# Feed-forward phase: constant setup, scratch-slot rotation and placement of the first block's transposes around the weight-stationary gate/up path

A Trainium2 kernel in Tile, reviewed for correctness before it was run.

## The reference

~~~python
import jax, jax.numpy as jnp
from jax import lax
import numpy as np
D_MODEL = 1024
BATCH = 1
SEQ = 256
DEPTH = 2
HEAD_DIM = 64
ATTN_Q_HEADS = 8
ATTN_KV_HEADS = 2
WINDOW = 128
SGU_GROUPS = 4
SGU_GROUP_DIM = 64
SGU_CHUNK = 128
GLA_HEADS = 4
GLA_KEY_DIM = 64
GLA_VALUE_DIM = 64
GLA_GATE_RANK = 16
GLA_TAU = 16.0
GLA_CHUNK = 64
D_FF = 2816
RMS_EPS = 1e-6
NEG_INF = -1e30
ATTN_Q_W = ATTN_Q_HEADS * HEAD_DIM
ATTN_KV_W = ATTN_KV_HEADS * HEAD_DIM
SGU_W = SGU_GROUPS * SGU_GROUP_DIM
GLA_QK_W = GLA_HEADS * GLA_KEY_DIM
GLA_V_W = GLA_HEADS * GLA_VALUE_DIM
MIX_W = ATTN_Q_W + SGU_W + GLA_V_W
IN_SPLITS = (ATTN_Q_W, ATTN_KV_W, ATTN_KV_W, SGU_W, SGU_W,
             GLA_QK_W, GLA_QK_W, GLA_V_W, GLA_V_W, GLA_GATE_RANK)
IN_W = ATTN_Q_W + 2 * ATTN_KV_W + 2 * SGU_W + 2 * GLA_QK_W + 2 * GLA_V_W + GLA_GATE_RANK
kernel_name = "hymba_style_swa_sgu_gla_macaron"
def rms_norm(x, g):
    xf = x.astype(jnp.float32)
    y = xf * lax.rsqrt(jnp.mean(xf * xf, axis=-1, keepdims=True) + RMS_EPS)
    return (y * g.astype(jnp.float32)).astype(x.dtype)
def swiglu_ffn(h, w_gate, w_up, w_down):
    return (jax.nn.silu(h @ w_gate) * (h @ w_up)) @ w_down
def split_columns(p):
    outs, start = [], 0
    for size in IN_SPLITS:
        outs.append(p[..., start:start + size])
        start += size
    return outs
def sliding_window_sink_attention(q, k, v, sinks):
    B, T, H, Dh = q.shape
    Hkv = k.shape[2]
    G = H // Hkv
    nb = T // WINDOW
    qb = q.astype(jnp.float32).reshape(B, nb, WINDOW, Hkv, G, Dh)
    def banded(t):
        cur = t.astype(jnp.float32).reshape(B, nb, WINDOW, Hkv, Dh)
        prev = jnp.pad(cur, ((0, 0), (1, 0), (0, 0), (0, 0), (0, 0)))[:, :-1]
        return jnp.concatenate([prev, cur], axis=2)
    kb, vb = banded(k), banded(v)
    scores = jnp.einsum('bnqhgd,bnkhd->bnhgqk', qb, kb) * (Dh ** -0.5)
    qi = jnp.arange(WINDOW)[:, None]
    kj = jnp.arange(2 * WINDOW)[None, :]
    rel = qi + WINDOW - kj
    band = (rel >= 0) & (rel < WINDOW)
    blk = jnp.arange(nb)[:, None, None]
    mask = band[None] & ((blk > 0) | (kj[None] >= WINDOW))
    scores = jnp.where(mask[None, :, None, None], scores, NEG_INF)
    sink = jnp.broadcast_to(sinks.astype(jnp.float32).reshape(1, 1, Hkv, G, 1, 1),
                            scores.shape[:-1] + (1,))
    probs = jax.nn.softmax(jnp.concatenate([scores, sink], axis=-1), axis=-1)[..., :-1]
    out = jnp.einsum('bnhgqk,bnkhd->bnqhgd', probs, vb)
    return out.reshape(B, T, H * Dh).astype(v.dtype)
def chunked_spatial_gating(u, v, v_norm, w_s, b_s):
    B, T, _ = u.shape
    nc = T // SGU_CHUNK
    vg = v.reshape(B, T, SGU_GROUPS, SGU_GROUP_DIM)
    vn = rms_norm(vg, v_norm.reshape(SGU_GROUPS, SGU_GROUP_DIM))
    vc = vn.reshape(B, nc, SGU_CHUNK, SGU_GROUPS, SGU_GROUP_DIM).astype(jnp.float32)
    w_causal = jnp.tril(w_s.astype(jnp.float32))
    s = jnp.einsum('gts,bnsgc->bntgc', w_causal, vc) + b_s.astype(jnp.float32).T[None, None, :, :, None]
    return (u.astype(jnp.float32) * s.reshape(B, T, SGU_W)).astype(u.dtype)
def gated_linear_attention(q, k, v, g_log, gate, out_norm):
    B, T, H, dk = q.shape
    dv = v.shape[-1]
    N = T // GLA_CHUNK
    C = GLA_CHUNK
    def chunk(t):
        return t.astype(jnp.float32).reshape(B, N, C, H, t.shape[-1]).transpose(0, 3, 1, 2, 4)
    qc = chunk(q) * (dk ** -0.5)
    kc, vc, gc = chunk(k), chunk(v), chunk(g_log)
    b = jnp.cumsum(gc, axis=-2)
    b_last = b[..., -1:, :]
    q_dec = qc * jnp.exp(b)
    k_intra = kc * jnp.exp(-b)
    k_state = kc * jnp.exp(b_last - b)
    causal = jnp.tril(jnp.ones((C, C), dtype=bool))
    attn = jnp.where(causal, jnp.einsum('bhncd,bhnsd->bhncs', q_dec, k_intra), 0.0)
    o_intra = jnp.einsum('bhncs,bhnse->bhnce', attn, vc)
    delta = jnp.einsum('bhncd,bhnce->bhnde', k_state, vc)
    decay = jnp.exp(b_last[..., 0, :])
    def step(S, inp):
        dec, dlt = inp
        return dec[..., None] * S + dlt, S
    S0 = jnp.zeros((B, H, dk, dv), jnp.float32)
    _, S_prev = lax.scan(step, S0, (decay.transpose(2, 0, 1, 3), delta.transpose(2, 0, 1, 3, 4)))
    S_prev = S_prev.transpose(1, 2, 0, 3, 4)
    o_inter = jnp.einsum('bhncd,bhnde->bhnce', q_dec, S_prev)
    o = (o_intra + o_inter).transpose(0, 2, 3, 1, 4).reshape(B, T, H, dv)
    o = rms_norm(o, out_norm) * jax.nn.silu(gate.astype(jnp.float32))
    return o.reshape(B, T, H * dv).astype(v.dtype)
def setup_inputs(seed: int = 0) -> dict:
    key = jax.random.key(seed)
    ks = jax.random.split(key, 24)
    f32 = jnp.float32
    def nrm(k, shape, scale):
        return jax.random.normal(k, shape, f32) * scale
    def gain(k, shape):
        return 1.0 + 0.02 * jax.random.normal(k, shape, f32)
    L, D, F = DEPTH, D_MODEL, D_FF
    return {
        "x": nrm(ks[0], (BATCH, SEQ, D), 1.0),
        "ffn1_norm": gain(ks[1], (L, D)),
        "ffn1_w_gate": nrm(ks[2], (L, D, F), D ** -0.5),
        "ffn1_w_up": nrm(ks[3], (L, D, F), D ** -0.5),
        "ffn1_w_down": nrm(ks[4], (L, F, D), F ** -0.5),
        "mix_norm": gain(ks[5], (L, D)),
        "w_in": nrm(ks[6], (L, D, IN_W), D ** -0.5),
        "attn_q_norm": gain(ks[7], (L, HEAD_DIM)),
        "attn_k_norm": gain(ks[8], (L, HEAD_DIM)),
        "attn_sinks": nrm(ks[9], (L, ATTN_Q_HEADS), 1.0),
        "sgu_v_norm": gain(ks[10], (L, SGU_W)),
        "sgu_w": nrm(ks[11], (L, SGU_GROUPS, SGU_CHUNK, SGU_CHUNK), SGU_CHUNK ** -0.5),
        "sgu_b": 1.0 + 0.1 * jax.random.normal(ks[12], (L, SGU_GROUPS, SGU_CHUNK), f32),
        "gla_w_gate_up": nrm(ks[13], (L, GLA_GATE_RANK, GLA_QK_W), GLA_GATE_RANK ** -0.5),
        "gla_b_gate": nrm(ks[14], (L, GLA_QK_W), 0.1),
        "gla_out_norm": gain(ks[15], (L, GLA_VALUE_DIM)),
        "w_out": nrm(ks[16], (L, MIX_W, D), MIX_W ** -0.5),
        "ffn2_norm": gain(ks[17], (L, D)),
        "ffn2_w_gate": nrm(ks[18], (L, D, F), D ** -0.5),
        "ffn2_w_up": nrm(ks[19], (L, D, F), D ** -0.5),
        "ffn2_w_down": nrm(ks[20], (L, F, D), F ** -0.5),
    }
def reference(x, ffn1_norm, ffn1_w_gate, ffn1_w_up, ffn1_w_down, mix_norm, w_in,
              attn_q_norm, attn_k_norm, attn_sinks, sgu_v_norm, sgu_w, sgu_b,
              gla_w_gate_up, gla_b_gate, gla_out_norm, w_out,
              ffn2_norm, ffn2_w_gate, ffn2_w_up, ffn2_w_down):
    B, T, _ = x.shape
    for l in range(DEPTH):
        x = x + 0.5 * swiglu_ffn(rms_norm(x, ffn1_norm[l]), ffn1_w_gate[l], ffn1_w_up[l], ffn1_w_down[l])
        h = rms_norm(x, mix_norm[l])
        p = h @ w_in[l]
        a_q, a_k, a_v, s_u, s_v, c_q, c_k, c_v, c_g, c_lr = split_columns(p)
        a_q = rms_norm(a_q.reshape(B, T, ATTN_Q_HEADS, HEAD_DIM), attn_q_norm[l])
        a_k = rms_norm(a_k.reshape(B, T, ATTN_KV_HEADS, HEAD_DIM), attn_k_norm[l])
        a_v = a_v.reshape(B, T, ATTN_KV_HEADS, HEAD_DIM)
        out_a = sliding_window_sink_attention(a_q, a_k, a_v, attn_sinks[l])
        out_b = chunked_spatial_gating(jax.nn.gelu(s_u), jax.nn.gelu(s_v),
                                       sgu_v_norm[l], sgu_w[l], sgu_b[l])
        gate_logits = (c_lr @ gla_w_gate_up[l] + gla_b_gate[l]).astype(jnp.float32)
        g_log = jax.nn.log_sigmoid(gate_logits) / GLA_TAU
        out_c = gated_linear_attention(
            c_q.reshape(B, T, GLA_HEADS, GLA_KEY_DIM),
            c_k.reshape(B, T, GLA_HEADS, GLA_KEY_DIM),
            c_v.reshape(B, T, GLA_HEADS, GLA_VALUE_DIM),
            g_log.reshape(B, T, GLA_HEADS, GLA_KEY_DIM),
            c_g.reshape(B, T, GLA_HEADS, GLA_VALUE_DIM),
            gla_out_norm[l])
        mixed = jnp.concatenate([out_a, out_b.astype(out_a.dtype), out_c.astype(out_a.dtype)], axis=-1)
        x = x + (mixed @ w_out[l]).astype(x.dtype)
        x = x + 0.5 * swiglu_ffn(rms_norm(x, ffn2_norm[l]), ffn2_w_gate[l], ffn2_w_up[l], ffn2_w_down[l])
    return x
_drawn_inputs = setup_inputs
def setup_inputs(seed=0):
    import zlib
    import numpy as np
    out = dict(_drawn_inputs(seed))
    spreads = {}
    factors = {'ffn1_norm': 4.033,
     'attn_q_norm': 8.0,
     'attn_k_norm': 8.0,
     'sgu_v_norm': 38.275,
     'gla_b_gate': 3.666,
     'gla_out_norm': 30.55,
     'ffn2_norm': 5.451,
     'attn_sinks': 8.0,
     'sgu_b': 5.538}
    for name, (base, spread) in spreads.items():
        noise = np.random.default_rng([zlib.crc32(name.encode()), seed]).standard_normal(out[name].shape)
        drawn = base * np.exp(spread * noise) if base else spread * noise
        out[name] = __import__('jax').numpy.asarray(drawn.astype(out[name].dtype))
    for name, factor in factors.items():
        out[name] = (out[name] * factor).astype(out[name].dtype)
    return out
~~~

## The kernel before

This version read memory that it had not written, or went out of bounds:

~~~text
RuntimeError: Attempt to read data for sbuf tensor ones_80 (id: 17) accessed memory that's uninitialized
~~~

~~~python
from contextlib import ExitStack
import concourse.bass as bass
import concourse.tile as tile
from concourse import mybir
from concourse.masks import make_identity
from concourse._compat import with_exitstack
F32 = mybir.dt.float32
F32R = mybir.dt.float32r
BF16 = mybir.dt.bfloat16
U32 = mybir.dt.uint32
AF = mybir.ActivationFunctionType
ALU = mybir.AluOpType
AX = mybir.AxisListType
ENG = mybir.EngineType
P = 128
D = 1024
KC = D // P
DFF = 2816
FB = 256
NJ = DFF // FB
L = 2
EPS = 1e-6
NEG = -1e30
W_IN = (512, 272, 512, 512, 512)
UW = 1024
RAW_BUFS = 4
HL_BUFS = 10
class Op:
    __slots__ = ("eng", "cost", "call", "deps", "succ", "rank", "bulk", "index", "end", "left", "ready")
    def __init__(self, eng, cost, call, bulk, index):
        self.eng, self.cost, self.call, self.bulk, self.index = eng, cost, call, bulk, index
        self.deps, self.succ, self.rank, self.end, self.ready = set(), [], 0.0, 0.0, 0.0
class Plan:
    LAT = 0.15
    SLACK = 0.5
    DMA_LAT = 2.0
    def __init__(self, nc):
        self.nc = nc
        self.ops = []
        self.hist = {}
        self.psum = set()
        self.last_bulk = None
    def _region(self, ap):
        t = ap.tensor.name
        dims = [tuple(x) for x in ap.ap]
        row, parts = dims[0]
        first, off = divmod(ap.offset, row)
        size = 2 if ap.dtype == BF16 else 4
        pm = 0
        for q in range(first // 32, (first + parts - 1) // 32 + 1):
            pm |= 1 << q
        if t in self.psum:
            return t, pm, 1
        spans = [(off, 1)]
        for step, n in sorted(dims[1:], key=lambda d: d[0]):
            if step == 0 or n == 1:
                continue
            out = []
            for a, w in spans:
                if step <= w:
                    out.append((a, w + step * (n - 1)))
                else:
                    out.extend((a + i * step, w) for i in range(n))
            spans = out
        fm = 0
        for a, w in spans:
            a, b = a * size // 32, ((a + w) * size - 1) // 32
            fm |= ((1 << (b - a + 1)) - 1) << a
        return t, pm, fm
    def add(self, eng, cost, call, writes, reads, bulk=False, after=()):
        op = Op(eng, cost, call, bulk, len(self.ops))
        for ap, w in [(a, True) for a in writes] + [(a, False) for a in reads]:
            t, pm, fm = self._region(ap)
            bank = t in self.psum
            kept = []
            for entry in self.hist.get(t, ()):
                o, p2, f2, w2 = entry
                hit = pm & p2 and fm & f2
                if o is not op and ((hit and (w or w2)) or (bank and o.eng != eng)):
                    op.deps.add(o)
                if not (w and o is not op and hit and p2 & ~pm == 0 and f2 & ~fm == 0):
                    kept.append(entry)
            kept.append((op, pm, fm, w))
            self.hist[t] = kept
        op.deps.update(after)
        if bulk:
            if self.last_bulk is not None:
                op.deps.add(self.last_bulk)
            self.last_bulk = op
        self.ops.append(op)
        return op
    def _space(self, *aps):
        return any(a.tensor.name in self.psum for a in aps)
    def mm(self, out, lhsT, rhs, start=True, stop=True, bulk=False):
        n = rhs.free_size()
        cost = n / 2400.0 + 0.012 if lhsT.dtype == F32R else 4 * n / 2400.0 + 0.005
        return self.add("PE", cost, lambda: self.nc.tensor.matmul(out, lhsT, rhs, start=start, stop=stop),
                        [out], [lhsT, rhs], bulk)
    def turn(self, out, in_, ident):
        return self.add("PE", 0.056 if in_.dtype == F32R else 0.109, lambda: self.nc.tensor.transpose(out=out, in_=in_, identity=ident),
                        [out], [in_, ident])
    def act(self, out, in_, func=AF.Copy, scale=1.0, bias=0.0, accum=None, extra=0.0, after=()):
        cost = ((61 if self._space(in_) else 112) + out.free_size()) / 1200.0 + extra
        reads, writes, kw = [in_], [out], {}
        for name, v in (("scale", scale), ("bias", bias)):
            if not isinstance(v, float):
                reads.append(v)
                cost += 0.093
        if accum is not None:
            writes.append(accum)
            kw["accum_out"] = accum
            cost += 0.093
        if func != AF.Copy:
            kw["bias"] = bias
        if func == AF.Copy and isinstance(scale, float) and scale == 1.0:
            call = lambda: self.nc.scalar.copy(out=out, in_=in_)
        else:
            call = lambda: self.nc.scalar.activation(out=out, in_=in_, func=func, scale=scale, **kw)
        return self.add("ACT", cost, call, writes, reads, after=after)
    def vec(self, name, after=(), **kw):
        aps = {k: v for k, v in kw.items() if hasattr(v, "tensor")}
        writes = [v for k, v in aps.items() if k in ("out", "accum_out")]
        reads = [v for k, v in aps.items() if k not in ("out", "accum_out")]
        n = max(v.free_size() for v in aps.values())
        psum = self._space(*aps.values())
        if name in ("tensor_scalar", "tensor_copy") and not psum:
            n //= 2
        cost = ((62 if psum else 66) + n) / 960.0
        cost += 0.063 * any(k.startswith("scalar") for k in aps)
        return self.add("DVE", cost, lambda: getattr(self.nc.vector, name)(**kw), writes, reads, after=after)
    def power(self, out, in0, in1):
        return self.add("POOL", 0.3 + 0.165 * out.free_size(),
                        lambda: self.nc.gpsimd.tensor_tensor(out=out, in0=in0, in1=in1, op=ALU.pow), [out], [in0, in1])
    def pool(self, cost, call, writes, reads=()):
        return self.add("POOL", cost, call, writes, reads)
    def load(self, out, in_):
        nbytes = out.free_size() * out.partition_size() * 4
        return self.add("DMA", max(0.1, nbytes / 360e3), lambda: self.nc.sync.dma_start(out=out, in_=in_), [out], [])
    def load_small(self, out, in_):
        return self.add("ACT", 0.1, lambda: self.nc.scalar.dma_start(out=out, in_=in_), [out], [])
    def store(self, out, in_, queue):
        eng, dma = (("DMA", self.nc.sync), ("ACT", self.nc.scalar))[queue]
        return self.add(eng, 0.1, lambda: dma.dma_start(out=out, in_=in_), [], [in_])
    def _lat(self, a, b):
        if a.eng == "DMA":
            return self.DMA_LAT + (self.SLACK if b.eng == "PE" else 0.0)
        if a.eng == b.eng:
            return 0.0 if a.eng == "PE" else 0.05
        return self.LAT + (self.SLACK if b.eng == "PE" else 0.0)
    def issue(self):
        for op in self.ops:
            op.left = len(op.deps)
            for d in op.deps:
                d.succ.append(op)
        for op in reversed(self.ops):
            op.rank = op.cost + max((self._lat(op, s) + s.rank for s in op.succ), default=0.0)
        engines = ("PE", "ACT", "DVE", "POOL", "DMA")
        free = dict.fromkeys(engines, 0.0)
        waiting = {e: [] for e in engines}
        for op in self.ops:
            if op.left == 0:
                waiting[op.eng].append(op)
        todo = len(self.ops)
        while todo:
            best = None
            for e in engines:
                if not waiting[e]:
                    continue
                t = max(free[e], min(o.ready for o in waiting[e]))
                if best is None or t < best[0]:
                    best = (t, e)
            t, e = best
            op = max((o for o in waiting[e] if o.ready <= t), key=lambda o: (not o.bulk, o.rank, -o.index))
            waiting[e].remove(op)
            op.call()
            free[e] = op.end = t + op.cost
            todo -= 1
            for s in op.succ:
                s.ready = max(s.ready, op.end + self._lat(op, s))
                s.left -= 1
                if s.left == 0:
                    waiting[s.eng].append(s)
        self.total = max(free.values())
@with_exitstack
def hybrid_trunk(ctx: ExitStack, tc: tile.TileContext, x_in, norms, w_gu1, w_d1, w_in, w_out,
                 w_gu2, w_d2, pcol, prow, sgu_wT, gla_wg, out):
    nc = tc.nc
    pl = Plan(nc)
    sb = ctx.enter_context(tc.tile_pool(name="sb", bufs=1))
    ps = ctx.enter_context(tc.tile_pool(name="ps", bufs=1, space=bass.MemoryType.PSUM))
    def tile_(name, *shape, dtype=F32, rows=P):
        return sb.tile([rows] + list(shape), dtype, tag=name, name=name)
    class Ring:
        def __init__(self, name, n, *shape, dtype=F32):
            self.tiles = [tile_(f"{name}{i}", *shape, dtype=dtype) for i in range(n)]
            self.i = -1
        def __call__(self):
            self.i += 1
            return self.tiles[self.i % len(self.tiles)]
    banks = {}
    for name in ("acc0", "acc1", "acc2", "acc3", "gu0", "gu1", "tr0", "tr1"):
        banks[name] = ps.tile([P, 512], F32, tag=name, name=name)
        pl.psum.add(banks[name].tensor.name)
    turns = {"gu": 0, "tr": 0}
    wide_turn = [0]
    def bank(kind):
        if kind == "wide":
            wide_turn[0] += 1
            return banks[("gu0", "tr0", "gu1", "tr1")[wide_turn[0] % 4]]
        if kind in turns:
            turns[kind] ^= 1
            return banks[f"{kind}{turns[kind]}"]
        return banks[kind]
    def cut(ap, pattern, **kw):
        return ap.rearrange(pattern, **kw)
    def spread(ap, shape):
        return ap.unsqueeze(len(ap.shape)).broadcast_to(shape)
    ident, ident_r = tile_("ident", P), tile_("ident_r", P, dtype=F32R)
    mhalf = tile_("mhalf", 8)
    amask = tile_("amask", 2, P)
    tri, upp, bdm = tile_("tri", P), tile_("upp", P), tile_("bdm", P)
    gcol = tile_("gcol", 3 * L, KC)
    xt = [tile_(f"x{t}", D) for t in range(2)]
    hx = tile_("hx", KC, 2, 2 * P, dtype=F32R)
    hT = [[hx[:, :, i, t * P:(t + 1) * P] for i in range(2)] for t in range(2)]
    ones, R = tile_("ones", P), tile_("R", 2 * P)
    mix_a = [tile_(f"ma{i}", 2, 4, P, dtype=F32R) for i in range(2)]
    mix_b = [cut(hT[1][i], "p (t c) q -> p t c q", t=2) for i in range(2)]
    q_hl = tile_("q_hl", 8, 2, 64, dtype=F32R)
    a_third = [cut(cut(q_hl[:, 4 * i:4 * i + 4], "p h a d -> p (h a d)"), "p (t f q) -> p t f q", t=2, f=2)
               for i in range(2)]
    uv = tile_("uv", 2, 512)
    vn = uv[:, :, 256:512]
    E = [cut(cut(uv, "p t c -> p (t c)"), "p (h k q) -> p h k q", h=8, k=1), tile_("e1", 8, 2, P)]
    flat = cut(E[1], "p h k q -> p (h k q)")
    acts = [flat[:, i * FB:(i + 1) * FB] for i in range(4)]
    gates_ = [flat[:, (4 + i) * FB:(5 + i) * FB] for i in range(2)]
    zs = [flat[:, i * 512:(i + 1) * 512] for i in range(4)]
    hg = Ring("hg", 2, 4, P)
    junk = cut(E[0], "p h k q -> p (h k q)").bitcast(BF16)[:, 0:D]
    raws = Ring("raw", RAW_BUFS, UW)
    his, los = Ring("wh", HL_BUFS, UW, dtype=F32R), Ring("wl", HL_BUFS, UW, dtype=F32R)
    rings = {}
    def small(name, n, depth=4):
        if name not in rings:
            rings[name] = Ring(name, depth, n)
        return rings[name]()
    col, row = tile_("col", 6), tile_("row", 328)
    sinks, og, vg = row[:, 0:8], row[:, 8:72], row[:, 72:328]
    wg = tile_("wg", 256, rows=17)
    wsT = tile_("wsT", 4, P)
    kT = [tile_(f"kT{i}", 2, 2, P, dtype=F32R) for i in range(2)]
    kgain = tile_("kgain", 1)
    lrT = tile_("lrT", 2, P, rows=17)
    v_pad = tile_("v_pad", 2, 2, 4, 64)
    kst = tile_("kst", 3, 256)
    attnT = tile_("attnT", 2, 2, 2, P)
    qn_ring = Ring("qn", 1, 8, 64)
    va = [tile_(f"va{t}", P) for t in range(2)]
    lr = [tile_(f"lr{t}", 16) for t in range(2)]
    kn = [tile_(f"kn{t}", 2, 2, 64) for t in range(2)]
    glog = tile_("glog", 2, 256)
    ep, em = tile_("ep", 2, 2, P), tile_("em", 2, 2, P)
    dec = tile_("dec", 2, 2, 2)
    qk = [tile_(f"qk{t}", 512) for t in range(2)]
    cg = tile_("cg", 2, 256)
    S = tile_("S", 3, 2, P)
    t2 = Ring("t2", 3, 512)
    class Unit:
        def __init__(self, src, width):
            self.src, self.width, self.h = src, width, None
        def split(self):
            w = self.width
            raw, self.h, self.l = raws(), his(), los()
            pl.load(raw[:, :w], self.src)
            pl.act(self.h[:, :w], raw[:, :w])
            for a, b in ((0, w // 2), (w // 2, w)):
                pl.vec("tensor_tensor", out=self.l[:, a:b], in0=raw[:, a:b], in1=self.h[:, a:b].bitcast(F32),
                       op=ALU.subtract)
    def units_of(src, width, n):
        return [Unit(src[:, i * width:(i + 1) * width], width) for i in range(n)]
    def ready(units):
        for u in units:
            if u.h is None:
                u.split()
    g = nc.gpsimd
    def select(t, pattern, base, mult, cmp, fill):
        pl.pool(0.3, lambda: g.affine_select(out=t, in_=t, pattern=pattern, base=base, channel_multiplier=mult,
                                             compare_op=cmp, fill=fill), [t], [t])
    def fill(t, v):
        pl.pool(0.1 + t.free_size() / 1100.0, lambda: g.memset(t, v), [t])
    pl.pool(0.5, lambda: make_identity(nc, ident), [ident])
    pl.vec("tensor_copy", out=ident_r, in_=ident)
    fill(mhalf, -0.5)
    pl.load_small(gcol, norms)
    for t in range(2):
        for n in range(2):
            s = slice(n * 512, (n + 1) * 512)
            pl.load(xt[t][:, s], x_in[t * P:(t + 1) * P, s])
    def constants():
        fill(ones, 1.0)
        fill(lrT, 1.0)
        for t in (v_pad, kst, attnT, amask, bdm):
            fill(t, 0.0)
        select(amask[:, 0, :], [[1, P]], 0, -1, ALU.is_gt, NEG)
        select(amask[:, 1, :], [[-1, P]], 0, 1, ALU.is_ge, NEG)
        fill(tri, 1.0 / 16.0)
        fill(tri[0:64, 64:128], 0.0)
        select(tri, [[1, P]], 0, -1, ALU.is_ge, 0.0)
        fill(upp, 1.0 / 16.0)
        fill(upp[64:128, 0:64], 0.0)
        select(upp, [[-1, P]], 0, 1, ALU.is_gt, 0.0)
        fill(bdm[0:64, 0:64], 1.0)
        fill(bdm[64:128, 64:128], 1.0)
    rstd = [None, None]
    last_silu = [None]
    def rsqrt_mean(name, n, ssum, scale):
        v = small("v" + name, n)
        pl.vec("tensor_scalar", out=v, in0=ssum, scalar1=scale, scalar2=EPS, op0=ALU.mult, op1=ALU.add)
        r = small("r" + name, n)
        pl.power(r, v, mhalf[:, :n])
        return r
    def split_psum(hi, lo, src):
        pl.act(hi, src)
        pl.vec("tensor_tensor", out=lo, in0=src, in1=hi.bitcast(F32), op=ALU.subtract)
    def mm3(dst, ah, al, wh, wl, start, stop):
        for i, (lhs, rhs) in enumerate(((ah, wh), (ah, wl), (al, wh))):
            pl.mm(dst, lhs, rhs, start=start and i == 0, stop=stop and i == 2, bulk=True)
    def residual(t, acc, scale, step):
        for c in range(0, D, step):
            s = slice(c, c + step)
            pl.vec("scalar_tensor_tensor", out=xt[t][:, s], in0=acc[c // 512][:, c % 512:c % 512 + step],
                   scalar=scale, in1=xt[t][:, s], op0=ALU.mult, op1=ALU.add)
    def norm(t, i):
        hi, lo = hT[t]
        for n in range(2):
            s = slice(4 * n, 4 * n + 4)
            tr = cut(bank("tr"), "p (k q) -> p k q", k=4)
            for k in range(4):
                pl.turn(tr[:, k, :], xt[t][:, (4 * n + k) * P:(4 * n + k + 1) * P], ident)
            h = hg()
            pl.vec("tensor_tensor", out=h, in0=tr, in1=spread(gcol[:, i, s], [P, 4, P]), op=ALU.mult)
            pl.act(hi[:, s, :], h)
            pl.vec("tensor_tensor", out=lo[:, s, :], in0=h, in1=hi[:, s, :].bitcast(F32), op=ALU.subtract)
        ss = small("ss1", 1)
        pl.act(junk, xt[t], AF.Square, accum=ss)
        rstd[t] = rsqrt_mean("n", 1, ss, 1.0 / D)
    def ffn_phase(l, gu, dn):
        acc = [[banks["acc0"], banks["acc1"]], [banks["acc2"], banks["acc3"]]]
        g_units = [units_of(gu[l, j], UW, 4) for j in range(NJ)]
        z_turn = [0]
        d_units = [units_of(dn[l, j], UW, 2) for j in range(NJ)]
        act_tiles = {}
        aT = [[cut(mix_a[i][:, s], "p (t f) q -> p t f q", t=2) for i in range(2)] for s in range(2)] + [a_third]
        def gate_up(j, t):
            o = bank("gu")
            hi, lo = hT[t]
            for kc in range(KC):
                u = g_units[j][kc // 2]
                s = slice((kc % 2) * 512, (kc % 2) * 512 + 512)
                mm3(o, hi[:, kc, :], lo[:, kc, :], u.h[:, s], u.l[:, s], kc == 0, kc == KC - 1)
            sg, a = gates_[t], acts[2 * (j % 2) + t]
            pl.act(sg, o[:, 0:FB], AF.Silu, scale=rstd[t], extra=1.283 if j == 0 and t == 0 else 0.0)
            last_silu[0] = pl.ops[-1]
            pl.vec("scalar_tensor_tensor", out=a, in0=o[:, FB:2 * FB], scalar=rstd[t], in1=sg,
                   op0=ALU.mult, op1=ALU.mult)
            act_tiles[j, t] = a
        def row_scale():
            b = bank("tr")
            d = hg()
            for t in range(2):
                pl.vec("tensor_scalar", out=d[:, t, :], in0=ident, scalar1=rstd[t], scalar2=None, op0=ALU.mult)
                pl.mm(b[:, t * P:(t + 1) * P], ones, d[:, t, :])
            pl.act(R, b[:, 0:2 * P])
        def gate_up_turned(j, b):
            z = zs[z_turn[0] % 4]
            z_turn[0] += 1
            for i in range(2):
                u, o = g_units[j][2 * b + i], bank("wide")
                for kc in range(KC):
                    c = slice(kc * P, (kc + 1) * P)
                    pl.mm(o, u.h[:, c], hx[:, kc], start=kc == 0, stop=False, bulk=True)
                    pl.mm(o[:, 256:512], u.l[:, c], hx[:, kc, 0, :], start=False, stop=kc == KC - 1, bulk=True)
                pl.act(z[:, i * 256:(i + 1) * 256], o[:, 256:512])
                pl.vec("tensor_tensor", out=z[:, i * 256:(i + 1) * 256], in0=o[:, 0:256],
                       in1=z[:, i * 256:(i + 1) * 256], op=ALU.add)
            z2 = cut(z, "p (i q) -> p i q", i=2)
            pl.vec("tensor_tensor", out=z2, in0=z2, in1=R.unsqueeze(1).broadcast_to([P, 2, 256]), op=ALU.mult)
            pl.act(z[:, 0:256], z[:, 0:256], AF.Silu)
            last_silu[0] = pl.ops[-1]
            a = z[:, 256:512]
            pl.vec("tensor_tensor", out=a, in0=a, in1=z[:, 0:256], op=ALU.mult)
            hi, lo = (x[:, :, b, :] for x in aT[j % 3])
            split_psum(hi, lo, cut(a, "p (t q) -> p t q", t=2))
        def turn_act(j):
            tr = cut(bank("tr"), "p (t f q) -> p t f q", t=2, f=2)
            for t in range(2):
                for f in range(2):
                    pl.turn(tr[:, t, f, :], act_tiles[j, t][:, f * P:(f + 1) * P], ident)
            split_psum(aT[j % 3][0], aT[j % 3][1], tr)
        def down(j, t):
            hi, lo = aT[j % 3]
            for f, n in ((0, 0), (1, 0), (0, 1), (1, 1)):
                u = d_units[j][f]
                s = slice(n * 512, (n + 1) * 512)
                mm3(acc[t][n], hi[:, t, f, :], lo[:, t, f, :], u.h[:, s], u.l[:, s],
                    j == 0 and f == 0, j == NJ - 1 and f == 1)
        ready(g_units[0])
        gate_up(0, 0)
        gate_up(0, 1)
        row_scale()
        for j in range(1, NJ):
            ready(g_units[j])
            gate_up_turned(j, 0)
            if j == 1:
                turn_act(0)
            gate_up_turned(j, 1)
            ready(d_units[j - 1])
            down(j - 1, 0)
            if j < NJ - 2:
                down(j - 1, 1)
            elif j == NJ - 1:
                down(j - 2, 1)
        ready(d_units[NJ - 1])
        def finish_a():
            down(NJ - 1, 0)
            return acc[0]
        def finish_b():
            down(NJ - 2, 1)
            down(NJ - 1, 1)
            return acc[1]
        return finish_a, finish_b, 0.5
    def mix_phase(l):
        pl.load(col, pcol[l])
        pl.load(row, prow[l].partition_broadcast(P))
        pl.vec("tensor_tensor", out=kgain, in0=col[:, 0:1], in1=col[:, 1:2], op=ALU.mult)
        pl.load(wg, gla_wg[l])
        pl.load(wsT, sgu_wT[l])
        select(wsT, [[0, 4], [1, P]], 0, -1, ALU.is_ge, 0.0)
        off, i_units = 0, []
        for n in W_IN:
            us = []
            for s in (2, 2, 2, 2) if n == 512 else (3, 3, 2):
                us.append((Unit(w_in[l, :, off:off + s * n], s * n), s))
                off += s * n
            i_units.append(us)
        o_units = units_of(w_out[l], D, KC)
        def proj(i, t, name):
            n = W_IN[i]
            ready([u for u, _ in i_units[i]])
            o = banks[name]
            hi, lo = hT[t]
            kc = 0
            for u, s in i_units[i]:
                for q in range(s):
                    c = slice(q * n, (q + 1) * n)
                    mm3(o[:, :n], hi[:, kc, :], lo[:, kc, :], u.h[:, c], u.l[:, c], kc == 0, kc == KC - 1)
                    kc += 1
            return o
        def group_rs(src, n, scale=1.0):
            sq = cut(t2()[:, :n * 64], "p (g c) -> p g c", c=64)
            pl.act(sq, src, AF.Square, scale=scale)
            ssum = small(f"ss{n}", n)
            pl.vec("tensor_reduce", out=ssum, in_=sq, axis=AX.X, op=ALU.add)
            return rsqrt_mean(f"g{n}", n, ssum, 1.0 / 64)
        def queries(t, o):
            o = cut(o, "p (h d) -> p h d", d=64)
            r = group_rs(o, 8, rstd[t])
            rr = small("rr8", 8)
            pl.vec("tensor_scalar", out=rr, in0=r, scalar1=rstd[t], scalar2=None, op0=ALU.mult)
            qn = qn_ring()
            pl.vec("tensor_tensor", out=qn, in0=o, in1=spread(rr, [P, 8, 64]), op=ALU.mult)
            pl.act(q_hl[:, :, 0, :], qn)
            pl.vec("tensor_tensor", out=q_hl[:, :, 1, :], in0=qn, in1=q_hl[:, :, 0, :].bitcast(F32), op=ALU.subtract)
            for i in range(2):
                b = bank("tr")
                tr = cut(b.bitcast(F32R), "p (c q) -> p c q", c=4)
                for c in range(4):
                    pl.turn(tr[:, c, :], cut(q_hl[:, 4 * i + c], "p a d -> p (a d)"), ident_r)
                dst, src = mix_a[i][:, t], cut(b, "p (c q) -> p c q", c=4)
                if i == 0:
                    pl.act(dst, src)
                else:
                    pl.vec("tensor_copy", out=dst, in_=src)
        def keys_values(t, o):
            pl.vec("tensor_scalar", out=lr[t], in0=o[:, 256:272], scalar1=rstd[t], scalar2=None, op0=ALU.mult)
            ko = cut(o[:, 0:128], "p (h d) -> p h d", d=64)
            r = group_rs(ko, 2, rstd[t])
            rr = small("rr2", 2)
            pl.vec("tensor_scalar", out=rr, in0=r, scalar1=rstd[t], scalar2=None, op0=ALU.mult)
            pl.vec("tensor_tensor", out=kn[t], in0=ko.unsqueeze(2).broadcast_to([P, 2, 2, 64]),
                   in1=rr.unsqueeze(2).unsqueeze(3).broadcast_to([P, 2, 2, 64]), op=ALU.mult)
            pl.act(va[t], o[:, 128:256], scale=rstd[t])
            tr = cut(bank("tr"), "p (c q) -> p c q", c=4)
            pl.turn(tr[0:16, 2, :], lr[t], ident)
            for g in range(2):
                pl.turn(tr[:, g, :], cut(kn[t][:, g], "p a d -> p (a d)"), ident)
            pl.vec("tensor_copy", out=lrT[0:16, t, :], in_=tr[0:16, 2, :])
            pl.act(kT[0][:, :, t, :], tr[:, 0:2, :], scale=kgain)
            pl.vec("scalar_tensor_tensor", out=kT[1][:, :, t, :], in0=tr[:, 0:2, :], scalar=kgain,
                   in1=kT[0][:, :, t, :].bitcast(F32), op0=ALU.mult, op1=ALU.subtract)
        def decay():
            z = cut(bank("gu"), "p (t c) -> p t c", t=2)
            for t in range(2):
                pl.mm(z[:, t, :], lrT[:, t, :], wg)
            a = cut(t2(), "p (t c) -> p t c", t=2)
            load = pl.add("ACT", 1.283, lambda: nc.scalar.preload_act_table_set("natural_log_exp_and_others"),
                          [], [], after=[last_silu[0]])
            pl.act(a, z, AF.Abs, after=[load])
            pl.act(a, a, AF.Exp, scale=-1.0)
            pl.act(a, a, AF.Ln, bias=1.0)
            pl.vec("scalar_tensor_tensor", out=glog, in0=z, scalar=0.0, in1=a, op0=ALU.min, op1=ALU.subtract)
            bT = cut(bank("gu"), "p (t r c) -> p t r c", t=2, r=2)
            for t in range(2):
                for p in range(2):
                    pl.mm(bT[:, t, p, :], glog[:, t, p * P:(p + 1) * P], tri)
            pl.act(ep, bT, AF.Exp)
            pl.act(em, bT, AF.Exp, scale=-1.0)
            bl = cut(bank("gu"), "p (t c) -> p t c", t=2)
            for t in range(2):
                pl.mm(bl[:, t, :], upp, glog[:, t, :])
            pl.act(kst[0:64, 0:3:2, :], bl[0:64], AF.Exp)
            pl.act(kst[64:128, 1, :], bl[64:128, 0], AF.Exp)
            pl.vec("tensor_copy", out=dec, in_=ep[:, :, :, 63::64])
        def gla_qk(t, o):
            pl.act(qk[t], o, scale=rstd[t])
            tr = cut(bank("tr"), "p (c q) -> p c q", c=4)
            for c in range(4):
                pl.turn(tr[:, c, :], qk[t][:, c * P:(c + 1) * P], ident)
            pl.vec("scalar_tensor_tensor", out=ep[:, t], in0=tr[:, 0:2, :], scalar=0.125, in1=ep[:, t],
                   op0=ALU.mult, op1=ALU.mult)
            pl.vec("tensor_tensor", out=em[:, t], in0=tr[:, 2:4, :], in1=em[:, t], op=ALU.mult)
            for c in range(2 - t):
                s = slice(64 * c, 64 * c + 64)
                n = 2 * t + c
                pl.vec("tensor_tensor", out=kst[s, n, :], in0=qk[t][s, 256:512], in1=kst[s, n, :], op=ALU.mult)
        def gla_scores():
            for par in range(2):
                s = slice(64 * par, 64 * par + 64)
                sc = cut(bank("gu"), "p (c q) -> p c q", c=4)
                for t in range(2):
                    for p in range(2):
                        pl.mm(sc[:, 2 * t + p, :], em[s, t, p, :], ep[s, t, p, :])
                dst = cut(attnT[:, par], "p t r c -> p (t r) c")
                mask = tri.bitcast(U32).unsqueeze(1).broadcast_to([P, 4, P])
                pl.add("DVE", 0.6, lambda dst=dst, mask=mask, sc=sc: nc.vector.copy_predicated(dst, mask, sc),
                       [dst], [mask, sc])
        def gla_vg(t, o):
            pl.act(v_pad[:, t, :, 0:4:3, :], cut(o[:, 0:256], "p (r a e) -> p r a e", r=2, a=2), scale=rstd[t])
            pl.vec("tensor_scalar", out=cg[:, t, :], in0=o[:, 256:512], scalar1=rstd[t], scalar2=None, op0=ALU.mult)
        def gla_state():
            d0 = cut(bank("gu"), "p (c r e) -> p c r e", c=2, r=2)
            for c in range(2):
                for p in range(2):
                    pl.mm(d0[:, c, p, :], kst[:, c, p * P:(p + 1) * P], v_pad[:, 0, p, 0:4:3, :])
            pl.vec("tensor_tensor", out=cut(S[:, 0:2], "p c r e -> p (c r) e"), in0=cut(d0, "p c r e -> p (c r) e"),
                   in1=bdm.unsqueeze(1).broadcast_to([P, 4, P]), op=ALU.mult)
            d1 = cut(bank("gu")[:, 0:256], "p (r e) -> p r e", r=2)
            for p in range(2):
                pl.mm(d1[:, p, :], kst[:, 2, p * P:(p + 1) * P], v_pad[:, 1, p, 0:4:3, :])
            pl.vec("tensor_tensor", out=S[:, 2], in0=d1, in1=bdm.unsqueeze(1).broadcast_to([P, 2, P]), op=ALU.mult)
            for n in (1, 2):
                for p in range(2):
                    pl.vec("scalar_tensor_tensor", out=S[:, n, p, :], in0=S[:, n - 1, p, :],
                           scalar=dec[:, n // 2, p, n % 2:n % 2 + 1], in1=S[:, n, p, :], op0=ALU.mult, op1=ALU.add)
        def gla_out():
            o = cut(bank("gu"), "p (t r e) -> p t r e", t=2, r=2)
            for t in range(2):
                for p in range(2):
                    for par in range(2):
                        if par == 1:
                            for c in range(2):
                                n = 2 * t + c
                                if n > 0:
                                    s = slice(64 * c, 64 * c + 64)
                                    pl.mm(o[s, t, p, :], ep[:, t, p, s], S[:, n - 1, p, :], start=False, stop=False)
                        pl.mm(o[:, t, p, :], attnT[:, par, t, p, :], v_pad[:, t, p, 2 * par:2 * par + 2, :],
                              start=par == 0, stop=par == 1)
            o8 = cut(o, "p t r (a e) -> p (t r a) e", a=2)
            r = group_rs(o8, 8)
            on = qn_ring()
            pl.vec("tensor_tensor", out=on, in0=o8, in1=spread(r, [P, 8, 64]), op=ALU.mult)
            return on
        def out_gate(after):
            th = cut(t2(), "p (t c) -> p t c", t=2)
            pl.act(th, cg, AF.Tanh, scale=0.5, after=after)
            pl.vec("scalar_tensor_tensor", out=cg, in0=th, scalar=1.0, in1=cg, op0=ALU.add, op1=ALU.mult)
            c8 = cut(cg, "p t (h e) -> p (t h) e", e=64)
            pl.vec("scalar_tensor_tensor", out=c8, in0=c8, scalar=0.5,
                   in1=og.unsqueeze(1).broadcast_to([P, 8, 64]), op0=ALU.mult, op1=ALU.mult)
        def gla_turn(on):
            pl.vec("tensor_tensor", out=on, in0=on, in1=cut(cg, "p t (h e) -> p (t h) e", e=64), op=ALU.mult)
            tr = cut(bank("tr"), "p (t r q) -> p t r q", t=2, r=2)
            for t in range(2):
                for p in range(2):
                    pl.turn(tr[:, t, p, :], on[:, 4 * t + 2 * p:4 * t + 2 * p + 2, :], ident)
            split_psum(mix_b[0][:, :, 0:2, :], mix_b[1][:, :, 0:2, :], tr)
        def scores(t):
            km = slice(0, 2) if t else slice(1, 2)
            mx = small("mx", 8, 2)
            for b in range(4):
                sc = cut(bank("gu"), "p (h k q) -> p h k q", h=2, k=2)
                for g in range(2):
                    h = 2 * b + g
                    q = mix_a[h // 4][:, t, h % 4, :]
                    for i in range(2):
                        pl.mm(sc[:, g], q, kT[i][:, g] if t else kT[i][:, :, 0, :], start=i == 0, stop=i == 1)
                for g in range(2):
                    h = 2 * b + g
                    pl.vec("tensor_tensor_reduce", out=E[t][:, h], in0=sc[:, g] if t else sc[:, g, g:g + 1],
                           in1=amask[:, km, :], scale=1.0, scalar=-3.0e38, op0=ALU.add, op1=ALU.max,
                           accum_out=mx[:, h:h + 1])
            return mx
        def softmax(t, mx):
            m, nm, es, sm, ri = (small(x, 8, 2) for x in ("m", "nm", "es", "sm", "ri"))
            pl.vec("scalar_tensor_tensor", out=m, in0=mx, scalar=0.125, in1=sinks, op0=ALU.mult, op1=ALU.max)
            pl.vec("tensor_scalar", out=nm, in0=m, scalar1=-1.0, scalar2=None, op0=ALU.mult)
            pl.vec("tensor_tensor", out=es, in0=sinks, in1=m, op=ALU.subtract)
            pl.act(es, es, AF.Exp)
            for h in range(8):
                pl.act(E[t][:, h], E[t][:, h], AF.Exp, scale=0.125, bias=nm[:, h:h + 1], accum=sm[:, h:h + 1])
            last = pl.ops[-1]
            pl.vec("tensor_tensor", out=sm, in0=sm, in1=es, op=ALU.add)
            pl.vec("reciprocal", out=ri, in_=sm)
            for h in range(8):
                pl.vec("tensor_scalar", out=E[t][:, h], in0=E[t][:, h], scalar1=ri[:, h:h + 1], scalar2=None,
                       op0=ALU.mult)
            return last
        def values(t):
            av = cut(banks["acc3"], "p (c q) -> p c q", c=4)
            kbs = (0, 1) if t else (0,)
            for i in kbs:
                for g in range(2):
                    tr = cut(bank("tr"), "p (c q) -> p c q", c=4)
                    for c in range(4):
                        pl.turn(tr[:, c, :], E[t][:, 2 * c + g, i, :], ident)
                    pT = hg()
                    if g == 0:
                        pl.act(pT, tr)
                    else:
                        pl.vec("tensor_copy", out=pT, in_=tr)
                    pl.mm(av[64 * g:64 * g + 64], va[i][:, 64 * g:64 * g + 64], pT, start=i == 0, stop=i == kbs[-1])
            split_psum(mix_a[0][:, t], mix_a[1][:, t], av)
        def sgu_in(t, o, after):
            pl.act(uv[:, t, :], o, AF.Gelu_apprx_tanh, scale=rstd[t], extra=0.0 if t else 1.283, after=after)
            v4 = cut(vn[:, t, :], "p (g c) -> p g c", c=64)
            r = group_rs(v4, 4)
            pl.vec("tensor_tensor", out=v4, in0=v4, in1=spread(r, [P, 4, 64]), op=ALU.mult)
            pl.vec("tensor_tensor", out=vn[:, t, :], in0=vn[:, t, :], in1=vg, op=ALU.mult)
        def sgu_out():
            s4 = cut(bank("gu"), "p (g t c) -> p g t c", g=4, t=2)
            for g in range(4):
                pl.mm(s4[:, g], wsT[:, g, :], vn[:, :, 64 * g:64 * g + 64])
            y = cut(t2(), "p (t c) -> p t c", t=2)
            for g in range(4):
                c = slice(64 * g, 64 * g + 64)
                pl.vec("scalar_tensor_tensor", out=y[:, :, c], in0=s4[:, g], scalar=col[:, 2 + g:3 + g],
                       in1=uv[:, :, c], op0=ALU.add, op1=ALU.mult)
            tr = cut(bank("tr"), "p (t r q) -> p t r q", t=2, r=2)
            for t in range(2):
                for p in range(2):
                    pl.turn(tr[:, t, p, :], y[:, t, p * P:(p + 1) * P], ident)
            split_psum(mix_b[0][:, :, 2:4, :], mix_b[1][:, :, 2:4, :], tr)
        queries(0, proj(0, 0, "acc0"))
        queries(1, proj(0, 1, "acc1"))
        keys_values(0, proj(1, 0, "acc2"))
        keys_values(1, proj(1, 1, "acc0"))
        decay()
        mx = scores(0)
        softmax(0, mx)
        gla_qk(0, proj(2, 0, "acc3"))
        gla_qk(1, proj(2, 1, "acc1"))
        mx = scores(1)
        gla_scores()
        values(0)
        last_exp = softmax(1, mx)
        gla_vg(0, proj(3, 0, "acc2"))
        gla_vg(1, proj(3, 1, "acc0"))
        gla_state()
        on = gla_out()
        values(1)
        sgu_in(0, proj(4, 0, "acc1"), [last_exp])
        sgu_in(1, proj(4, 1, "acc2"), [last_exp])
        out_gate([last_exp])
        gla_turn(on)
        sgu_out()
        acc = [[banks["acc0"], banks["acc1"]], [banks["acc3"], banks["acc2"]]]
        def out_chunk(c, t):
            ready([o_units[c]])
            m = mix_a if c < 4 else mix_b
            u = o_units[c]
            for n in range(2):
                s = slice(n * 512, (n + 1) * 512)
                mm3(acc[t][n], m[0][:, t, c % 4, :], m[1][:, t, c % 4, :], u.h[:, s], u.l[:, s], c == 0, c == KC - 1)
        for t in range(2):
            for c in range(4):
                out_chunk(c, t)
        for c in range(4, 6):
            out_chunk(c, 0)
        def finish_a():
            for c in range(6, 8):
                out_chunk(c, 0)
            return acc[0]
        def finish_b():
            for c in range(4, 8):
                out_chunk(c, 1)
            return acc[1]
        return finish_a, finish_b, 1.0
    for t in range(2):
        norm(t, 0)
    n_norm = 0
    for l in range(L):
        for kind in range(3):
            if kind == 1:
                fa, fb, sc = mix_phase(l)
            else:
                fa, fb, sc = ffn_phase(l, *((w_gu1, w_d1) if kind == 0 else (w_gu2, w_d2)))
            n_norm += 1
            if n_norm == 1:
                constants()
            for t, f in enumerate((fa, fb)):
                acc = f()
                if n_norm < 3 * L:
                    residual(t, acc, sc, 512)
                    norm(t, n_norm)
                else:
                    residual(t, acc, sc, 256)
                    for n in range(4):
                        s = slice(n * 256, (n + 1) * 256)
                        pl.store(out[t * P:(t + 1) * P, s], xt[t][:, s], n % 2)
    with tc.manual_schedule(engines={ENG.PE, ENG.Activation, ENG.DVE, ENG.Pool, ENG.SP}):
        pl.issue()
def _layout(inp):
    import numpy as np
    a = {k: np.ascontiguousarray(v) for k, v in inp.items()}
    def tiles(w):
        return np.ascontiguousarray(w)
    def gate_up(g, u):
        gu = np.stack([g.reshape(L, KC, P, NJ, FB), u.reshape(L, KC, P, NJ, FB)], axis=4)
        first = gu[:, :, :, :1].transpose(0, 3, 2, 1, 4, 5).reshape(L, 1, P, KC * 2 * FB)
        rest = gu[:, :, :, 1:].reshape(L, KC, P, NJ - 1, 2, 2, P).transpose(0, 3, 2, 5, 4, 1, 6)
        return np.concatenate([first, rest.reshape(L, NJ - 1, P, KC * 2 * FB)], axis=1)
    def down(w):
        return tiles(w.reshape(L, NJ, 2, P, D).transpose(0, 1, 3, 2, 4)).reshape(L, NJ, P, 2 * D)
    w = a["w_in"]
    aq = w[:, :, 0:512].reshape(L, D, 2, 4, 64).transpose(0, 1, 3, 2, 4).reshape(L, D, 512)
    kvl = np.concatenate([w[:, :, 512:768], w[:, :, 2304:2320]], axis=2)
    groups = [aq, kvl, w[:, :, 1280:1792], w[:, :, 1792:2304], w[:, :, 768:1280]]
    w_in = np.concatenate(
        [g.reshape(L, KC, P, g.shape[2]).transpose(0, 2, 1, 3).reshape(L, P, -1) for g in groups], axis=2)
    w = a["w_out"]
    att = w[:, 0:512].reshape(L, 2, 4, 64, D).transpose(0, 2, 1, 3, 4).reshape(L, 512, D)
    wo = np.concatenate([att, w[:, 768:1024], w[:, 512:768]], axis=1)
    w_out = wo.reshape(L, KC, P, D).transpose(0, 2, 1, 3).reshape(L, P, KC * D)
    norms = np.stack([a["ffn1_norm"], a["mix_norm"], a["ffn2_norm"]], axis=1)
    norms = norms.reshape(3 * L, KC, P).transpose(2, 0, 1)
    qg, kg = a["attn_q_norm"], a["attn_k_norm"]
    pcol = np.concatenate([np.concatenate([qg, qg], axis=1)[:, :, None], np.concatenate([kg, kg], axis=1)[:, :, None],
                           a["sgu_b"].transpose(0, 2, 1)], axis=2)
    sinks = a["attn_sinks"].reshape(L, 2, 4).transpose(0, 2, 1).reshape(L, 8)
    prow = np.concatenate([sinks, a["gla_out_norm"], a["sgu_v_norm"]], axis=1)
    wsT = a["sgu_w"].transpose(0, 3, 1, 2)
    wg = np.concatenate([a["gla_w_gate_up"], a["gla_b_gate"][:, None, :]], axis=1)
    return [
        ("x", a["x"].reshape(256, D)),
        ("norms", norms),
        ("w_gu1", gate_up(a["ffn1_w_gate"], a["ffn1_w_up"])),
        ("w_d1", down(a["ffn1_w_down"])),
        ("w_in", w_in),
        ("w_out", w_out),
        ("w_gu2", gate_up(a["ffn2_w_gate"], a["ffn2_w_up"])),
        ("w_d2", down(a["ffn2_w_down"])),
        ("pcol", pcol),
        ("prow", prow),
        ("sgu_wT", wsT),
        ("gla_wg", wg),
    ]
def kernel(**inputs):
    import numpy as np
    import concourse.bacc as bacc
    from concourse.bass_utils import run_bass_kernel_spmd
    nc = bacc.Bacc("TRN2", target_bir_lowering=False, num_devices=1)
    arrays, args = {}, []
    for name, v in _layout(inputs):
        v = np.ascontiguousarray(v)
        arrays[f"in_{name}"] = v
        args.append(nc.dram_tensor(f"in_{name}", v.shape, mybir.dt.from_np(v.dtype), kind="ExternalInput").ap())
    args.append(nc.dram_tensor("out", (256, D), F32, kind="ExternalOutput").ap())
    with tile.TileContext(nc) as tc:
        hybrid_trunk(tc, *args)
    r = run_bass_kernel_spmd(nc, [arrays], core_ids=[0])
    return r.results[0]["out"].reshape(1, 256, D)
~~~

## The change

Gate/up blocks 1 to 10 are computed with the weights stationary, so activations come out transposed and need no PE transposes. Their RMS scale is therefore a row `R`, built by a matmul of `ones` with a scaled identity. The change fills `ones` during the prologue. It also transposes block 0's activations before the turned blocks start, and starts the `zs` rotation at slot 2 so that the first turned block stays clear of block 0's activation tiles.

~~~diff
--- before.py
+++ after.py
@@ -291,15 +291,15 @@
         pl.pool(0.1 + t.free_size() / 1100.0, lambda: g.memset(t, v), [t])
     pl.pool(0.5, lambda: make_identity(nc, ident), [ident])
     pl.vec("tensor_copy", out=ident_r, in_=ident)
     fill(mhalf, -0.5)
+    fill(ones, 1.0)
     pl.load_small(gcol, norms)
     for t in range(2):
         for n in range(2):
             s = slice(n * 512, (n + 1) * 512)
             pl.load(xt[t][:, s], x_in[t * P:(t + 1) * P, s])
     def constants():
-        fill(ones, 1.0)
         fill(lrT, 1.0)
         for t in (v_pad, kst, attnT, amask, bdm):
             fill(t, 0.0)
         select(amask[:, 0, :], [[1, P]], 0, -1, ALU.is_gt, NEG)
@@ -347,9 +347,9 @@
         rstd[t] = rsqrt_mean("n", 1, ss, 1.0 / D)
     def ffn_phase(l, gu, dn):
         acc = [[banks["acc0"], banks["acc1"]], [banks["acc2"], banks["acc3"]]]
         g_units = [units_of(gu[l, j], UW, 4) for j in range(NJ)]
-        z_turn = [0]
+        z_turn = [2]
         d_units = [units_of(dn[l, j], UW, 2) for j in range(NJ)]
         act_tiles = {}
         aT = [[cut(mix_a[i][:, s], "p (t f) q -> p t f q", t=2) for i in range(2)] for s in range(2)] + [a_third]
         def gate_up(j, t):
@@ -408,13 +408,12 @@
         ready(g_units[0])
         gate_up(0, 0)
         gate_up(0, 1)
         row_scale()
+        turn_act(0)
         for j in range(1, NJ):
             ready(g_units[j])
             gate_up_turned(j, 0)
-            if j == 1:
-                turn_act(0)
             gate_up_turned(j, 1)
             ready(d_units[j - 1])
             down(j - 1, 0)
             if j < NJ - 2:
~~~

## The check

The check is the build for the chip, then a run in the instruction-level simulator with its race detector on. The run must end, and the outputs must be finite and agree with the reference within bounds. The ways it can end:

A. it passes
B. a data race: two accesses to the same memory (SBUF, PSUM or DRAM) that nothing orders, a PSUM bank conflict among them
C. a semaphore race: a wait that different increments can meet, or an increment or clear that is not ordered with a wait and can change what the wait sees
D. deadlock or hang: instructions wait on each other for ever, whether the build finds the cycle, the simulator stops, or the run times out
E. NaN or inf turns up in an output or on the way
F. wrong values: finite, but they differ from the reference by more than the check allows
G. a read of memory that was never written or still holds another tile's data, or an access out of bounds
H. the build refuses the kernel: no space, an operand or instruction that the hardware rules do not allow, or a check of the builder such as low-precision accumulation
I. the chip stops the program with an error

## The review, before the run

**Order of `ones`.** `Plan.add` derives dependencies from the order in which operations are added. `fill(ones, 1.0)` now precedes every `row_scale()`, so `pl.mm(b[...], ones, d[:, t, :])` depends on the Pool memset. The other fills left in `constants()` (`lrT`, `v_pad`, `kst`, `attnT`, `amask`, `bdm`, `tri`, `upp`) are read only in `mix_phase`. That phase is added after `if n_norm == 1: constants()`. Safe.

**Scratch aliasing in `e1`.** In float columns, `acts[0..1]` are 0:512, `gates_` are 1024:1536, and `zs[i]` is 512i:512i+512.
- With `z_turn = [2]`, block (1,0) takes 1024:1536. It overlaps only `gates_`, whose readers are added earlier in `gate_up(0, t)`.
- Block (1,1) takes 1536:2048.
- Block (2,0) takes 0:512, after `turn_act(0)` has read `acts`.
- Each later slot returns after four turned half-blocks, and its last readers (`split_psum`) are added within its own half-block. Safe.

**Layout of the turned path.** `rest` is transposed to [L, j, P, b, i, kc, col], so unit `2 * b + i` holds 8×128 columns and `c = kc*P` selects one K chunk. `hx[:, kc]` is 512 contiguous columns: 256 hi tokens, then 256 lo tokens. `o[:, 0:256]` receives Wh·hi and `o[:, 256:512]` receives Wh·lo + Wl·hi. These are the same three terms as `mm3`, and the two halves are summed afterwards. `R[m, n]` is the sum over k of ones × diag(rstd), which is rstd of token n. The token order t·128+q matches `hx`, and scaling precedes Silu. `x[:, :, b, :]` puts ff half b in slot f, as `down` expects. Safe.

**PSUM flags (least trusted place).** The kc=0 matmul writes all 512 columns with start. By the Trainium skill's PSUM page this clears the bank's written bits and then sets them for the columns written, so every later matmul in the bank accumulates. Columns 0:256 never receive `stop=True`; only the last matmul on 256:512 does. The same page says the stop flag has no effect on hardware. The remaining doubt is a simulator check that follows groups per element.

**Bank sharing.** "wide" rotates over tr0, gu1, tr1, gu0, while "gu" and "tr" toggle independently. Every user adds its writes and reads as one block before the bank is taken again. `Plan` treats a bank as one region and orders different engines on it. ACT reads 256:512, then DVE reads 0:256 with a true dependency through `z`, so these two cannot collide.

**Activation slots.** `aT` has three slots: two halves of `mix_a`, and `q_hl`. `down(8,1)` runs after block 10 writes slot 1 and reads slot 2. `finish_b` reads slots 0 and 1. For t=1 the order is 0..7, 8, 9, 10, so start at j=0 and stop at j=10 are correct.

**Weight rings (10 deep).** From `d_units[8][0]`, seven more splits happen before `down(8,1)`. The eight `o_units` fit. No unit is used after its tile is reassigned.

**Other aliases.** `mix_b` is `hT[1]`, written by `gla_turn` and `sgu_out` after `proj(4,1)` is added. `norm(1)` rewrites it after `finish_b`. `uv`/`E[0]`/`junk` are used in sequence. Region masks round outwards to 32 bytes and 32 partitions, and pruned history stays ordered transitively.

**Races, semaphores, deadlock.** Every tile has its own tag with one buffer, and no semaphore is written by hand. The issue order is topological, so waits point backwards. DMA loads are recorded as writes and keep write-after-read order.

**Build.** The earlier version reached an uninitialized-read error at run time. Allocation and operand shapes are unchanged, so a new refusal is unlikely.

**Numerics.** The split drops only lo·lo, as the untouched blocks do. `R` uses an fp32 matmul with one nonzero term per sum.

A 0.82, B 0.02, C 0.01, D 0.02, E 0.01, F 0.06, G 0.03, H 0.02, I 0.01

Forecast: A.

## The result

The version passed the check. It also gave the right result on a Trainium2 chip.

## Why

**`ones` before `row_scale`.** `Plan.add` builds its edges from the order of the `add` calls. In the earlier version `fill(ones, 1.0)` sat in `constants()`, which runs only after the first `ffn_phase` has returned. By then `pl.mm(b[:, t * P:(t + 1) * P], ones, d[:, t, :])` had been added. The memset therefore took a write-after-read edge on the matmul, and the read came first. The earlier run shows the result: an uninitialised read of `ones_80`. Now the fill is added in the prologue, and the same mechanism makes the matmul wait for it. The fills left behind serve only `mix_phase`, which is added later.

**Block 0's activations in `e1`.** `acts[0]` and `acts[1]` are float columns 0:512, exactly `zs[0]`. In the earlier code the first turned half-block took `zs[0]` and was added before `turn_act(0)`. `Plan` would have kept that order faithfully, so the transposes would have read block 1's data: finite wrong values, not a race. That version stopped on `ones`, so this second fault is a reading of the code, not run.

Two edits each close it. `turn_act(0)` now precedes the loop, so its reads are added before any write to `zs`. With `z_turn = [2]`, (1,0) takes 1024:1536, (1,1) takes 1536:2048, and 0:512 is first taken by (2,0). Slot 2 overlaps `gates_`, whose last readers are added in `gate_up(0, t)`. By the code either edit alone would do; neither alone was run.

**Two products in one bank.** At kc=0 the first matmul writes all 512 columns with `start=kc == 0`. The second, on `o[:, 256:512]`, has `start=False` and adds. Columns 0:256 end as Wh·hi and columns 256:512 as Wh·lo + Wl·hi. By the Trainium skill's PSUM page a start clears the written bits of the whole bank in the quadrants written. Had the second matmul carried a start at kc=0, it would have lost Wh·lo of chunk 0, and the kc=1 matmul would then have overwritten chunk 0 in columns 0:256. The missing stop on columns 0:256 did no harm in either run.

**Readers of that bank.** `pl.act(z[:, i * 256:(i + 1) * 256], o[:, 256:512])` comes first. The DVE add reads both `o[:, 0:256]` and that same part of `z`, so it follows the copy. `Plan` also adds an edge between different engines on one bank: `(bank and o.eng != eng)`. The "wide", "gu" and "tr" counters can hand out the same bank, but each use adds its reads before the next use is added.

**Late `down` calls.** With NJ = 11, `down(8, 1)` is put off until j = 10. Blocks 9 and 10 write `aT[0]` and `aT[1]`, while block 8 sits in `aT[2]`. After `d_units[8][0]` seven more units are split (one down, four gate/up, two down), within `HL_BUFS = 10`. Three fewer buffers would already let the seventh of these splits reuse its tile before that read.

**Scale.** `R` holds rstd per token, since each sum has one nonzero product of one and rstd. Its token order t·128+q matches `hx`.

**Not settled.** The runs show the whole version passing. They do not measure the margin of error or test the edits separately.

## On a chip

The Trainium skill's PSUM page says that written bits persist from the previous kernel on the core, and that two engines on one bank and quadrant at once raise an error; the check counts the second among its data races. The turned blocks start each bank with a start flag and order its readers, by the code. Here the version also gave the right result on a Trainium2 chip, which covers that run but not every timing.

## The review in hindsight

The forecast was right. The deciding step was "`Plan.add` derives dependencies from the order in which operations are added", applied first to `ones` and then to the `e1` slots. The columns of `acts`, `gates_` and `zs` were worked out, and the first uses of slots 2 and 0 were checked against the last readers of the views they overlap.

The place called least trusted, the 256 columns that never get a stop flag, proved harmless.

One thing was left out. The review checked the new slot order but did not say that the earlier order would have overwritten block 0's activations before `turn_act(0)` read them. That comparison would have shown why, by the code, a repair of `ones` alone would not have been enough, and that the two remaining edits overlap in purpose. It does not change the forecast.

## What to carry to other kernels

When a planner derives dependencies from the order of recording, a constant must be recorded before its first reader; recorded later, its fill is forced behind the read, as the earlier run showed. After an uninitialised read is repaired, read on past that point, because the run stopped there and tested nothing behind it. Where views share one scratch tile, write out the columns of each view and the last reader of each slot for the first trips. Where two accumulations are open at once in the same PSUM bank and quadrant, check which matmul carries the start flag: a start on any but the first one issued there clears the written bits of the other, whose next matmul then overwrites its partial sum.
